# Start-up of the first projection: loading and splitting weight unit 0 and the first activation chunk in smaller pieces, with renumbered semaphore waits

A Trainium2 kernel in raw Bass, reviewed for correctness before it was run.

## The reference

~~~python
import math, functools
import jax, jax.numpy as jnp
from jax import lax
import numpy as np
D_MODEL = 1024
BATCH = 1
SEQ = 512
DEPTH = 1
DEC_BATCH = 1
DEC_SEQ = 256
PAST_LEN = 128
D_MIX = D_MODEL
D_ATT = D_MIX // 2
D_CONV = D_MIX - D_ATT
ATT_HEAD_DIM = 64
N_ATT_HEADS = D_ATT // (2 * ATT_HEAD_DIM)
N_MAPS = 2 * N_ATT_HEADS
V_HEAD_DIM = 2 * ATT_HEAD_DIM
CONV_WIDTH = 3
D_IN = 3 * D_ATT + 3 * D_CONV
Q_BLOCK = 128
NUM_BUCKETS = 32
MAX_DISTANCE = 128
N_GROUPS = 4
EXPERTS_PER_GROUP = 4
N_EXPERTS = N_GROUPS * EXPERTS_PER_GROUP
TOP_K_IN_GROUP = 2
D_EXPERT = 256
PLE_DIM = 256
EPS = 1e-6
kernel_name = "hymba_diffattn_shortconv_hmoe_encoder"
def rmsnorm(x, g):
    xf = x.astype(jnp.float32)
    y = xf * lax.rsqrt(jnp.mean(xf * xf, axis=-1, keepdims=True) + EPS)
    return (y * g.astype(jnp.float32)).astype(x.dtype)
def t5_bucket(rel):
    half = NUM_BUCKETS // 2
    max_exact = half // 2
    ret = (rel > 0).astype(jnp.int32) * half
    n = jnp.abs(rel)
    nf = jnp.maximum(n, 1).astype(jnp.float32)
    large = max_exact + (jnp.log(nf / max_exact) / math.log(MAX_DISTANCE / max_exact)
                         * (half - max_exact)).astype(jnp.int32)
    large = jnp.minimum(large, half - 1)
    return ret + jnp.where(n < max_exact, n, large)
def diff_attention(q, k, v, lam, rel_bias):
    B, _, S, d = q.shape
    nb = S // Q_BLOCK
    scale = 1.0 / math.sqrt(ATT_HEAD_DIM)
    q_blocks = q.reshape(B, N_MAPS, nb, Q_BLOCK, d).transpose(2, 0, 1, 3, 4)
    starts = jnp.arange(nb, dtype=jnp.int32) * Q_BLOCK
    k_pos = jnp.arange(S, dtype=jnp.int32)
    def one_block(args):
        qb, start = args
        q_pos = start + jnp.arange(Q_BLOCK, dtype=jnp.int32)
        bucket = t5_bucket(k_pos[None, :] - q_pos[:, None])
        bias = rel_bias[bucket].astype(jnp.float32).transpose(2, 0, 1)
        s = jnp.einsum('bhqd,bhkd->bhqk', qb, k).astype(jnp.float32) * scale + bias[None]
        p = jax.nn.softmax(s, axis=-1).reshape(B, N_ATT_HEADS, 2, Q_BLOCK, S)
        a = (p[:, :, 0] - lam * p[:, :, 1]).astype(v.dtype)
        return jnp.einsum('bhqk,bhkv->bhqv', a, v)
    o = lax.map(one_block, (q_blocks, starts))
    return o.transpose(1, 0, 3, 2, 4).reshape(B, S, N_ATT_HEADS, V_HEAD_DIM)
def short_conv3(h, w):
    hp = jnp.pad(h, ((0, 0), (1, 1), (0, 0)))
    return w[0] * hp[:, :-2] + w[1] * hp[:, 1:-1] + w[2] * hp[:, 2:]
def hier_moe(h, w_group, b_group, w_erouter, b_erouter, w_gate_up, w_down):
    B, S, D = h.shape
    t = h.reshape(B * S, D)
    g_logits = (t @ w_group + b_group).astype(jnp.float32)
    p_group = jax.nn.softmax(g_logits, axis=-1)
    g_idx = jnp.argmax(p_group, axis=-1)
    g_w = jnp.max(p_group, axis=-1)
    e_logits = (t @ w_erouter + b_erouter).astype(jnp.float32).reshape(-1, N_GROUPS, EXPERTS_PER_GROUP)
    e_sel = jnp.take_along_axis(e_logits, g_idx[:, None, None], axis=1)[:, 0]
    p_exp = jax.nn.softmax(e_sel, axis=-1)
    top_v, top_i = lax.top_k(p_exp, TOP_K_IN_GROUP)
    top_v = top_v / jnp.sum(top_v, axis=-1, keepdims=True)
    expert_id = g_idx[:, None] * EXPERTS_PER_GROUP + top_i
    combine = jnp.sum(jax.nn.one_hot(expert_id, N_EXPERTS, dtype=jnp.float32)
                      * (g_w[:, None] * top_v)[..., None], axis=1).astype(h.dtype)
    out = jnp.zeros_like(t)
    for e in range(N_EXPERTS):
        gu = t @ w_gate_up[e]
        y = (jax.nn.silu(gu[:, :D_EXPERT]) * gu[:, D_EXPERT:]) @ w_down[e]
        out = out + combine[:, e:e + 1] * y
    return out.reshape(B, S, D)
def encode(x, p, norm_mix, w_in, q_norm, k_norm, lambda_q1, lambda_k1, lambda_q2, lambda_k2,
           attn_sub_norm, conv_w, w_out, rel_bias, norm_ffn, w_group, b_group, w_erouter, b_erouter,
           w_gate_up, w_down, w_ple_proj, w_ple_gate, ple_norm):
    B, S, _ = x.shape
    for i in range(DEPTH):
        h = rmsnorm(x, norm_mix[i])
        z = h @ w_in[i]
        q, k, v, b_g, c_g, xc = jnp.split(
            z, [D_ATT, 2 * D_ATT, 3 * D_ATT, 3 * D_ATT + D_CONV, 3 * D_ATT + 2 * D_CONV], axis=-1)
        q = rmsnorm(q.reshape(B, S, N_MAPS, ATT_HEAD_DIM), q_norm[i]).transpose(0, 2, 1, 3)
        k = rmsnorm(k.reshape(B, S, N_MAPS, ATT_HEAD_DIM), k_norm[i]).transpose(0, 2, 1, 3)
        v = v.reshape(B, S, N_ATT_HEADS, V_HEAD_DIM).transpose(0, 2, 1, 3)
        lambda_init = 0.8 - 0.6 * math.exp(-0.3 * i)
        lam = (jnp.exp(jnp.sum(lambda_q1[i].astype(jnp.float32) * lambda_k1[i].astype(jnp.float32)))
               - jnp.exp(jnp.sum(lambda_q2[i].astype(jnp.float32) * lambda_k2[i].astype(jnp.float32)))
               + lambda_init)
        o_att = diff_attention(q, k, v, lam, rel_bias)
        o_att = (rmsnorm(o_att, attn_sub_norm[i]) * (1.0 - lambda_init)).reshape(B, S, D_ATT)
        o_conv = b_g * short_conv3(c_g * xc, conv_w[i])
        x = x + jnp.concatenate([o_att, o_conv], axis=-1) @ w_out[i]
        h = rmsnorm(x, norm_ffn[i])
        x = x + hier_moe(h, w_group[i], b_group[i], w_erouter[i], b_erouter[i], w_gate_up[i], w_down[i])
        e = rmsnorm(p[i] @ w_ple_proj[i], ple_norm[i])
        x = x + jax.nn.sigmoid(x @ w_ple_gate[i]) * e
    return x
def setup_inputs(seed: int = 0) -> dict:
    key = jax.random.key(seed)
    ks = jax.random.split(key, 26)
    f32 = jnp.float32
    nrm = lambda k, shape, s: jax.random.normal(k, shape, f32) * s
    gain = lambda k, shape: 1.0 + 0.02 * jax.random.normal(k, shape, f32)
    return {
        "x_prompt": nrm(ks[0], (BATCH, SEQ, D_MODEL), 1.0),
        "x_sample": nrm(ks[1], (DEC_BATCH, DEC_SEQ, D_MODEL), 1.0),
        "p_prompt": nrm(ks[2], (DEPTH, BATCH, SEQ, PLE_DIM), 1.0),
        "p_sample": nrm(ks[3], (DEPTH, DEC_BATCH, DEC_SEQ, PLE_DIM), 1.0),
        "norm_mix": gain(ks[4], (DEPTH, D_MODEL)),
        "w_in": nrm(ks[5], (DEPTH, D_MODEL, D_IN), D_MODEL ** -0.5),
        "q_norm": gain(ks[6], (DEPTH, ATT_HEAD_DIM)),
        "k_norm": gain(ks[7], (DEPTH, ATT_HEAD_DIM)),
        "lambda_q1": nrm(ks[8], (DEPTH, ATT_HEAD_DIM), 0.1),
        "lambda_k1": nrm(ks[9], (DEPTH, ATT_HEAD_DIM), 0.1),
        "lambda_q2": nrm(ks[10], (DEPTH, ATT_HEAD_DIM), 0.1),
        "lambda_k2": nrm(ks[11], (DEPTH, ATT_HEAD_DIM), 0.1),
        "attn_sub_norm": gain(ks[12], (DEPTH, V_HEAD_DIM)),
        "conv_w": nrm(ks[13], (DEPTH, CONV_WIDTH, D_CONV), CONV_WIDTH ** -0.5),
        "w_out": nrm(ks[14], (DEPTH, D_MIX, D_MODEL), D_MIX ** -0.5),
        "rel_bias": nrm(ks[15], (NUM_BUCKETS, N_MAPS), 0.1),
        "norm_ffn": gain(ks[16], (DEPTH, D_MODEL)),
        "w_group": nrm(ks[17], (DEPTH, D_MODEL, N_GROUPS), D_MODEL ** -0.5),
        "b_group": nrm(ks[18], (DEPTH, N_GROUPS), 0.01),
        "w_erouter": nrm(ks[19], (DEPTH, D_MODEL, N_EXPERTS), D_MODEL ** -0.5),
        "b_erouter": nrm(ks[20], (DEPTH, N_EXPERTS), 0.01),
        "w_gate_up": nrm(ks[21], (DEPTH, N_EXPERTS, D_MODEL, 2 * D_EXPERT), D_MODEL ** -0.5),
        "w_down": nrm(ks[22], (DEPTH, N_EXPERTS, D_EXPERT, D_MODEL), D_EXPERT ** -0.5),
        "w_ple_proj": nrm(ks[23], (DEPTH, PLE_DIM, D_MODEL), PLE_DIM ** -0.5),
        "w_ple_gate": nrm(ks[24], (DEPTH, D_MODEL, D_MODEL), D_MODEL ** -0.5),
        "ple_norm": gain(ks[25], (DEPTH, D_MODEL)),
    }
def reference(x_prompt, x_sample, p_prompt, p_sample, norm_mix, w_in, q_norm, k_norm,
              lambda_q1, lambda_k1, lambda_q2, lambda_k2, attn_sub_norm, conv_w, w_out, rel_bias,
              norm_ffn, w_group, b_group, w_erouter, b_erouter, w_gate_up, w_down,
              w_ple_proj, w_ple_gate, ple_norm):
    layer = functools.partial(
        encode, norm_mix=norm_mix, w_in=w_in, q_norm=q_norm, k_norm=k_norm,
        lambda_q1=lambda_q1, lambda_k1=lambda_k1, lambda_q2=lambda_q2, lambda_k2=lambda_k2,
        attn_sub_norm=attn_sub_norm, conv_w=conv_w, w_out=w_out, rel_bias=rel_bias,
        norm_ffn=norm_ffn, w_group=w_group, b_group=b_group, w_erouter=w_erouter,
        b_erouter=b_erouter, w_gate_up=w_gate_up, w_down=w_down,
        w_ple_proj=w_ple_proj, w_ple_gate=w_ple_gate, ple_norm=ple_norm)
    y_prompt = layer(x_prompt, p_prompt)
    y_sample = layer(x_sample, p_sample)
    return (y_prompt, y_sample)
_drawn_inputs = setup_inputs
def setup_inputs(seed=0):
    import zlib
    import numpy as np
    out = dict(_drawn_inputs(seed))
    spreads = {}
    factors = {'q_norm': 3.594,
     'k_norm': 2.901,
     'lambda_k1': 8.0,
     'lambda_q2': 8.0,
     'attn_sub_norm': 4.706,
     'norm_ffn': 2.847,
     'b_group': 6.245,
     'b_erouter': 5.25,
     'ple_norm': 7.369}
    for name, (base, spread) in spreads.items():
        noise = np.random.default_rng([zlib.crc32(name.encode()), seed]).standard_normal(out[name].shape)
        drawn = base * np.exp(spread * noise) if base else spread * noise
        out[name] = __import__('jax').numpy.asarray(drawn.astype(out[name].dtype))
    for name, factor in factors.items():
        out[name] = (out[name] * factor).astype(out[name].dtype)
    return out
~~~

## The kernel before

This version passed the check below.

Parts that the change does not touch are left out, as marked.

~~~python
from contextlib import ExitStack
import numpy as np
import concourse.bass as bass
from concourse import mybir
F32 = mybir.dt.float32
F32R = mybir.dt.float32r
F16 = mybir.dt.float16
I32 = mybir.dt.int32
U32 = mybir.dt.uint32
ALU = mybir.AluOpType
ACT = mybir.ActivationFunctionType
AX_X = mybir.AxisListType.X
P = 128
D = 1024
KD = D // P
SEQS = (512, 256)
TOK = sum(SEQS)
TILES = TOK // P
PROMPT_TILES = SEQS[0] // P
D_ATT = 512
HEADS = 4
MAPS = 2 * HEADS
HD = 64
VD = 128
BUCKETS = 32
MAX_DISTANCE = 128
G = 4
EPG = 4
E = G * EPG
DE = 256
PLE = 256
EPS = 1e-6
LAMBDA_INIT = 0.2
N = 512
ROUTES = G + E
PAIRS = 2 * TOK
OVER_TILES = PAIRS // (P + 1)
MOE_TILES = E + OVER_TILES
LOOP_TILE = E - 1
SKIP = 2048
LEVELS = TOK // P
COLS = 1 + LEVELS * E
MOE_ORDER = list(range(E))
CONV_B, X_B, GATE_B, Q_B, K_B, V_B = range(6)
IN_UNITS, OUT_UNITS, PLE_UNITS, MOE_UNITS, FIN_UNITS = 24, 8, 2, 6, 8
# ... lines 46 to 48 left out
WS = 8
RS = 6
GW = 896
REL = 1024
C_ID, C_J, C_DESC, C_D16, C_THR = 0, 128, 256, 260, 276
C_T = C_THR + LEVELS + 1
C_ONE, C_SEQ = C_T + E, C_T + 2 * E
L_IOTA, L_TOK = 0, P
L_N = L_TOK + 2 * TILES
SETS = OVER_TILES + 2
C_N = C_SEQ + SETS
# ... lines 60 to 79 left out
def build(nc, x, xT, pT, w_in, w_out, w_ple, w_moe, w_gate, w_route, gains, cols, rows, rel_bias,
          consts, counts, hot, late, zeros, y_prompt, y_sample):
    bias_dram = nc.dram_tensor("bias_table", (MAPS, REL), F32, kind="Internal").ap()
    h2_dram = nc.dram_tensor("h2_rows", (TOK, D), F32, kind="Internal").ap()
    x2_dram = nc.dram_tensor("x2_rows", (TOK, D), F32, kind="Internal").ap()
    y_dram = nc.dram_tensor("moe_rows", (PAIRS, D), F32, kind="Internal").ap()
    ctx = ExitStack()
    with ctx:
        base = 16512
        sizes = dict(W=WS * 8192, RAW=RS * 4096, A=49152, R1=12288, R2=12288, R3=12288, R4=12288,
                     TMP=8192, X=7168, S=9568)
# ... lines 91 to 102 left out
        W = sb("w_split", [P, WS, 2, 2, N], F32R, "W")
        RAW = sb("w_raw", [P, RS, 2, N], F32, "RAW")
# ... lines 105 to 250 left out
        bank = [ctx.enter_context(nc.psum_tensor(f"bank{i}", [P, N], F32)) for i in range(8)]
        def sem(name):
            return ctx.enter_context(nc.semaphore(name))
# ... lines 254 to 340 left out
        LAST = E - 1
        LATE = MOE_ORDER[LAST - 2]
        assert MOE_ORDER[LAST - 1] == LATE + 1
        PIECES = [((2 * (i % 2), 0, N), (2 * (i % 2) + 1, N, D)) for i in range(TILES - 1)] + [
            ((2, 0, N), (3, N, N + N // 2), (1, N + N // 2, D))]
        PICKS = (0, 1, 2, 0, 3, 4, 5)
        PICK_OF = (0, 1, 2, 4, 5, 6)
        CONSUMED = [(1, j) for j in range(4)] + [(2, j) for j in range(4)] + [(1, 4), (1, 5)]
# ... lines 349 to 351 left out
        STREAM = [u for u in CONSUMED if u[0] > 1] + [(LAST + 1, g) for g in range(FIN_UNITS)]
        AT = {u: k for k, u in enumerate(STREAM)}
        WSLOT = {(1, j): 2 + (j + 2) % 6 for j in range(6)}
# ... lines 355 to 378 left out
        def moe_hi(unit, sets=None):
# ... lines 380 to 384 left out
            w_free(nc.scalar, unit)
            nc.scalar.activation(W[:, WSLOT[unit], 0], src, ACT.Copy).then_inc(hi_done, 1)
        def moe_lo(unit):
            nc.vector.wait_ge(hi_done, MOE0 + AT[unit] + 1)
            slot = WSLOT[unit]
            nc.vector.tensor_tensor(W[:, slot, 1], moe_raw(unit)[0], f(W[:, slot, 0]),
                                    ALU.subtract).then_inc(lo_done, 1)
        def raw(u):
            return RAW[:, u % RS], raw_ld[u % RS], u // RS + 1
        def split_hi(u):
            src, loaded, n = raw(u)
            nc.scalar.wait_ge(loaded, 16 * n)
            nc.scalar.activation(W[:, u % WS, 0], src, ACT.Copy).then_inc(hi_done, 1)
        def split_lo(u):
            nc.vector.wait_ge(hi_done, u + 1)
            nc.vector.tensor_tensor(W[:, u % WS, 1], raw(u)[0], f(W[:, u % WS, 0]),
                                    ALU.subtract).then_inc(lo_done, 1)
        def three(out, hi, lo, whi, wlo, first, last):
            nc.tensor.matmul(out, hi, whi, start=first, stop=False)
# ... lines 404 to 409 left out
        TJ = {Q_B: 0, K_B: 6}
# ... lines 411 to 413 left out
        def across(out, i, k, w, first, last):
            for c in range(*span(i)[0].indices(4)):
# ... lines 416 to 423 left out
                nc.tensor.matmul(o_, w[:, 0, k % 2, tk(c)], xl, start=False, stop=False)
                ins = nc.tensor.matmul(o_, w[:, 1, k % 2, tk(c)], xh, start=False, stop=last and done)
            return ins
        def keys(i):
            return (0, SEQS[0]) if i < PROMPT_TILES else (SEQS[0], SEQS[1])
        ITEMS = [(0, 0), (0, 1), (1, 0), (2, 0), (3, 0), (1, 1), (2, 1), (3, 1)] + [
            (h, i) for i in range(2, TILES) for h in range(HEADS)]
        NI = len(ITEMS)
        VP = PROMPT_TILES
        V_AT = {1 + j: j for j in range(4)}
        LATE_UNITS = {2 + j: OUT0 + 4 + j for j in range(4)}
        LAST_ITEM = [max(w for w in range(NI) if ITEMS[w][1] == i) for i in range(TILES)]
        O_AT = {LAST_ITEM[i] + 2: i for i in range(TILES)}
        CONV_AT = {**{5: (0, 0), 6: (0, 1)},
                   **{9 + 4 * i + half: (i + 1, half) for i in range(4) for half in range(2)}}
        ATT_AT = {7 + 4 * i + half: (i, half) for i in range(TILES - 1) for half in range(2)}
        STAT_AT = {9 + 4 * i: i for i in range(4)}
        H2_AT = {10 + 4 * i: i for i in range(4)}
        SPLIT_AT = {7 + 4 * i: i + 1 for i in range(5)}
        PLE_BANK = ((5, 6), (1, 2), (5, 6), (1, 2), (5, 6), (3, 4))
        ROUTE_AT = {13 + 4 * i: i for i in range(3)}
        TOP_AT = {14 + 4 * i + part: (i, part) for i in range(3) for part in range(3)}
        FIRST_HI = (0, 1, 3, 2)
        block = ctx.enter_context(nc.Block())
        @block.sync
        def _(sp):
            def unit(src, u):
                dst, loaded, _ = raw(u)
                if u >= RS:
                    sp.wait_ge(lo_done, u - RS + 1)
                sp.dma_start(dst, src).then_inc(loaded, 16)
            def x_row(i):
                if i >= 3:
                    sp.wait_ge(a_xq, i - 2)
                elif i == 2:
                    sp.wait_ge(a_xh, 4)
                sp.dma_start(xrow[i % 3][:], x[tk(i)]).then_inc(xrow_ld[i % 3], 16)
            def toeplitz(h):
                src = bass.AP(bias_dram.tensor, 2 * h * REL + 1,
                              [[1, P], [REL, 2], [1, GW]])
                sp.dma_start(toep[h][:], src).then_inc(toep_ld[h], 16)
            sp.dma_start(xTr[0][:, 0], xT[0, :, 0]).then_inc(part_ld[0], 16)
            sp.dma_start(RAW[:, 0, 0], w_in[0][:, 0]).then_inc(raw_ld[0], 16)
            sp.dma_start(RAW[:, 0, 1], w_in[0][:, 1]).then_inc(xrow_ld[1], 16)
            sp.dma_start(xTr[0][:, 1], xT[0, :, 1]).then_inc(xrow_ld[2], 16)
            for j in range(1, 4):
                sp.dma_start(xTr[j][:], xT[j]).then_inc(part_ld[j], 16)
                unit(w_in[j], j)
            for i in range(3):
                x_row(i)
            for u in range(4, PLE0):
                if u == 6:
                    for i in range(3, TILES):
                        x_row(i)
                unit(w_in[u] if u < OUT0 else w_out[u - OUT0], u)
                if u == 8:
                    sp.wait_ge(a_b, 2)
                    sp.dma_start(bias_dram, bias_sb[:]).then_inc(b_st, 16)
                if u == 20:
                    sp.dma_start(cl[:], late).then_inc(late_ld, 16)
                    for j in range(2):
                        sp.dma_start(y_dram[j * TOK:j * TOK + P], zeros).then_inc(late_ld, 16)
                    sp.wait_ge(b_st, 16)
                    sp.wait_ge(a_xq, TILES)
                    toeplitz(0)
            sp.wait_ge(pe_acc, TILES * V_B + VP)
            for h in range(1, HEADS):
                toeplitz(h)
            sp.wait_ge(pe_acc, 36)
            sp.dma_start(gain2[:], gains[1]).then_inc(gain2_ld, 16)
            def x_again(i):
                if i == 0:
                    sp.wait_ge(lo_done, PLE0 - 1)
                else:
                    sp.wait_ge(d_x2, 2 * i)
# ... lines 499 to 515 left out
            def moe_unit(unit):
# ... lines 517 to 522 left out
                if t > 4:
                    last_use = (t - 3, j) if j < 6 else (t - 1, j - 6)
                    sp.wait_ge(lo_done, MOE0 + AT[last_use] + 1)
                sp.dma_start(dst, src).then_inc(loaded, 16)
            for i in range(1, TILES):
# ... lines 528 to 540 left out
            for j in range(4, 6):
                sp.wait_ge(lo_done, MOE0 + j - RS + 1)
                sp.dma_start(RAW[:, (MOE0 + j) % RS], w_moe[E - 1, j]).then_inc(lp_ld[j], 16)
            store_h2(TILES - 2)
            sp.wait_ge(pe_wo, 2 * TILES - 1)
# ... lines 546 to 558 left out
            def set_unit(src, j):
                sp.dma_start(RAW[:, (MOE0 + j) % RS], src[j]).then_inc(lp_ld[j], 16)
            n = sp.value_load(trips[0:1, 0:1], min_val=1, max_val=OVER_TILES + 1)
            src = expert(0)
# ... lines 563 to 594 left out
            def x2_again(i):
                sp.wait_ge(lo_done, MOE0 + AT[(LAST - 1 if i < 4 else LAST), i] + 1)
                sp.dma_start(x2[i][:], x2_dram[tk(i)]).then_inc(room_ld[i], 16)
            def pick(q):
# ... lines 599 to 602 left out
            def pick_first(half):
                c = slice(half * N, (half + 1) * N)
                for j, buf in ((0, ga), (1, gb)):
                    sp.dma_start(buf[1][:, c], y_dram[j * TOK:j * TOK + P, c]).then_inc(part_ld[half], 16)
            x2_again(0)
            sp.wait_ge(y_st[0], 16 * 6)
            sp.wait_ge(y_st[1], 16 * 7)
            sp.wait_ge(lp_done, 1)
            sp.wait_ge(lo_done, MOE0 + AT[LAST - 1, 5] + 1)
            for half in range(2):
                pick_first(half)
# ... lines 614 to 641 left out
        def _(pool):
# ... lines 643 to 681 left out
            def fetch(buf, rows_, loaded):
                pool.indirect_dma_start(buf[:], None, h2_dram,
                                        bass.IndirectOffsetOnAxis(ap=rows_, axis=0),
                                        bounds_check=TOK - 1, oob_is_err=False).then_inc(loaded, 16)
            def put(buf, rows_, stored):
                pool.indirect_dma_start(y_dram, bass.IndirectOffsetOnAxis(ap=rows_, axis=0),
# ... lines 688 to 719 left out
            with pool.Fori(0, n) as i:
                pool.wait_ge(lp_ay, i * 2 + 2)
                pool.sem_inc(g_go, 1)
                put(yb[0], now_d[:], lp_st)
                pool.wait_ge(lp_st, i * 16 + 16)
                pool.sem_inc(lp_free, 1)
                pool.tensor_copy(now_d[:], dst_u[:, bass.ds(column(i), 1)]).then_inc(g_now, 1)
                pool.tensor_copy(now_u[:], src_u[:, bass.ds(column(i + 1), 1)]).then_inc(g_now, 1)
                pool.wait_ge(g_now, i * 2 + 4)
                pool.wait_ge(lp_xg, i * 16 + 32)
                pool.wait_ge(lp_xt, i * 2 + 4)
                pool.sem_inc(g_go, 1)
                fetch(xg[0], now_u[:], lp_xg)
            pool.sem_inc(lp_done, 1)
            for t in range(1, LAST + 1):
                if t + 3 <= LAST:
                    gather_x(t + 3)
                pool.wait_ge(a_y, 2 * t)
                if t == LAST - 1:
                    for half in range(2):
                        pool.wait_ge(part_ld[half], 48)
                put(yb[t % 2], dst_u[:, t:t + 1], y_st[t % 2])
            pool.wait_ge(lp_xg, n * 16 + 32)
            pool.sem_inc(g_go, 1)
            pool.wait_ge(a_ple, 3 * TILES)
            inv_root(e_ssq[:], TILES, EPS).then_inc(g_es, 1)
        @block.scalar
        def _(act):
            act.dma_start(colv[:, 0:15 + 2 * KD], cols).then_inc(gain_ld, 16)
            def x_hi(k):
                if k == 1:
                    act.wait_ge(xrow_ld[2], 16)
                elif k % 2 == 0:
                    act.wait_ge(part_ld[k // 2], 16)
                act.activation(hTp[:, 0, k], xTr[k // 2][:, k % 2, 0:SEQS[0]], ACT.Copy,
                               scale=colv[:, 23 + k:24 + k]).then_inc(a_xh, 1)
            def x_hi_sample(k):
                act.activation(hTs[:, 0, k], xTr[k // 2][:, k % 2, SEQS[0]:TOK], ACT.Copy,
                               scale=colv[:, 23 + k:24 + k]).then_inc(a_xh, 1)
            def x_square(i):
                act.wait_ge(xrow_ld[i % 3], 16 * (i // 3 + 1 + (i % 3 > 0)))
                act.activation(xrow[i % 3][:], xrow[i % 3][:], ACT.Square, scale=D ** -0.5,
                               accum_out=x_rstd[:, i:i + 1]).then_inc(a_xq, 1)
            def table(func, c):
                act.activation(tabs[:, c:c + 1], eps[:], func)
            act.wait_ge(dch, 1)
            table(ACT.Sqrt, 0)
            act.wait_ge(gain_ld, 16)
            x_hi(0)
            act.wait_ge(raw_ld[0], 16)
            act.activation(W[:, 0, 0, 0], RAW[:, 0, 0], ACT.Copy).then_inc(a_xh, 1)
            x_hi_sample(0)
            x_hi(1)
            act.wait_ge(xrow_ld[1], 16)
            act.activation(W[:, 0, 0, 1], RAW[:, 0, 1], ACT.Copy).then_inc(hi_done, 1)
            x_hi_sample(1)
            for j in range(1, 4):
                for k in (2 * j, 2 * j + 1):
                    x_hi(k)
                    x_hi_sample(k)
                split_hi(j)
            act.dma_start(cst[:], consts).then_inc(c_ld, 16)
            act.dma_start(halves16[:], counts).then_inc(c_ld, 16)
            act.dma_start(lamv[:], rows[:, 0:4 * HD]).then_inc(c_ld, 16)
            act.dma_start(bias_row[:], rows[:, 4 * HD:4 * HD + ROUTES]).then_inc(c_ld, 16)
            act.dma_start(relb[0:BUCKETS, :], rel_bias).then_inc(c_ld, 16)
            act.dma_start(hot_sb[:], hot).then_inc(c_ld, 16)
            act.dma_start(wr[:], w_route).then_inc(c_ld, 16)
            for i in range(3):
                x_square(i)
            split_hi(4)
            split_hi(5)
            for i in range(3, TILES):
                x_square(i)
            split_hi(6)
            split_hi(7)
            act.wait_ge(g_xr, 2)
            def exps(w):
                nk = keys(ITEMS[w][1])[1]
                for m in range(2):
                    act.wait_ge(d_s, 2 * w + m + 1)
# ... lines 801 to 803 left out
            def next_unit(b, i):
                u = 4 * (b + 1) + i
                if b > CONV_B and i < 4:
                    slot_free(act, u)
                    split_hi(u)
# ... lines 809 to 813 left out
            for b in range(6):
                for i in range(TILES if b < V_B else VP):
                    n = TILES * b + i
                    if b == CONV_B:
                        act.wait_ge(pe_acc, n + 1)
                        cs, ts, sample = span(i)
                        act.activation(cT[:, cs, ts], bank[n][:].rearrange("p (c t) -> p c t", c=1 + sample),
                                       ACT.Copy).then_inc(acc_free[n % 3], 1)
                    elif b == X_B and i == 1:
                        act.wait_ge(pe_b, 3)
                        for func, dst in ((ACT.Square, rs2), (ACT.Copy, rs)):
                            for q in range(2):
                                act.activation(dst[q][:], bank[3 + q][:, 0:SEQS[q]], func).then_inc(a_b, 1)
                    elif b in (Q_B, K_B):
                        r = n - TILES * Q_B
# ... lines 829 to 844 left out
                if b == CONV_B:
                    for half in range(2):
                        act.wait_ge(pe_b, half + 1)
                        act.activation(bias_sb[:, half * N:(half + 1) * N], bank[6 + half][0:MAPS],
                                       ACT.Copy, scale=-1.0).then_inc(a_b, 1)
                    act.wait_ge(dch, 4)
                    act.activation(lam[:, 0:2], lam[:, 0:2], ACT.Exp).then_inc(a_lam, 1)
            def evac_aT(w):
                nk = keys(ITEMS[w][1])[1]
                act.wait_ge(pe_at, w + 1)
                if w >= 2:
                    act.wait_ge(pe_o, w - 1)
                act.activation(aT[w % 2][:, 0:nk], bank[7][:, 0:nk], ACT.Copy).then_inc(a_at, 1)
            def o_out(w):
                h, i = ITEMS[w]
# ... lines 860 to 862 left out
                if i >= 3:
                    act.wait_ge(pe_ot, i - 2)
                act.activation(o_tok[i % 3][:, h * VD:(h + 1) * VD], o_, ACT.Copy, scale=z).then_inc(a_o, 1)
                if w >= 1:
                    act.wait_ge(a_o, 2 * w)
                act.activation(ojunk[:], o_, ACT.Square, scale=z,
                               accum_out=o_ssq[:, c:c + 1]).then_inc(a_o, 1)
            def mix_hi(i):
# ... lines 871 to 873 left out
                act.activation(mixA[i % 2][0][:], bank[7][:].rearrange("p (k t) -> p k t", k=4),
                               ACT.Copy, scale=gs[:]).then_inc(a_mix, 1)
            def split_conv_hi(i):
                if i >= 2:
                    act.wait_ge(pe_wo, 2 * (i - 2) + 2)
                act.activation(conv_hi[i % 2][:], gc[i], ACT.Copy).then_inc(a_mixc, 1)
            def x2_stats(i):
                ss = x2_ssq[:, i:i + 1]
                act.wait_ge(d_x2, 2 * i + 2)
                if i == 0:
                    act.wait_ge(lo_done, PLE0)
                elif i >= 2:
                    act.wait_ge(h_st[i % 2], 16 * (i // 2))
                act.activation(h2[i % 2][:], x2[i][:], ACT.Square, scale=D ** -0.5,
                               accum_out=ss).then_inc(a_x2, 1)
            def x2T_out(i, half, b=7):
                act.wait_ge(pe_h2, 2 * i + half + 1)
                if i == 0:
                    act.wait_ge(lo_done, PLE0)
                elif half == 0:
                    act.wait_ge(pe_r, i)
                act.activation(x2Ts[i][:, 4 * half:4 * half + 4], bank[b][:].rearrange(
                    "p (k t) -> p k t", k=4), ACT.Copy).then_inc(a_h2, 1)
            for w in range(1, NI + 1):
                if w - 1 in O_AT:
# ... lines 899 to 920 left out
            def first_hi(j):
                slot_free(act, MOE0 + WSLOT[1, j] - 2)
                _, loaded, k = raw(MOE0 + j)
                act.wait_ge(loaded, 16 * k)
                act.activation(W[:, WSLOT[1, j], 0], first_raw[j][:], ACT.Copy).then_inc(lp_hi, 1)
            def last_stats(half):
                c = slice(half * N, (half + 1) * N)
# ... lines 928 to 938 left out
            act.wait_ge(p_ld, 16)
            act.activation(pTs[0][:], p_raw[:], ACT.Copy).then_inc(a_p, 1)
            first_hi(0)
            first_hi(1)
# ... lines 943 to 953 left out
            def ple_out(i):
                for half in range(2):
                    act.wait_ge(pe_ple, 2 * i + half + 1)
                    act.activation(ple[i][:, half * N:(half + 1) * N], bank[PLE_BANK[i][half]][:],
                                   ACT.Copy).then_inc(a_ple, 1)
            act.wait_ge(d_p, 1)
            ple_out(0)
# ... lines 961 to 987 left out
            def y_out(t):
# ... lines 989 to 992 left out
                for half in range(2):
                    act.wait_ge(pe_y, 2 * t - 1 + half)
                    act.activation(yb[t % 2][:, half], bank[4 + half][:], ACT.Copy).then_inc(a_y, 1)
            def loop_hi(i, j):
                act.wait_ge(lp_ld[j], i * 16 + 16)
                act.activation(W[:, WSLOT[1, j], 0], RAW[:, (MOE0 + j) % RS], ACT.Copy).then_inc(lp_hi, 1)
            for half in range(2):
                act.wait_ge(lp_xt, half + 1)
# ... lines 1001 to 1007 left out
            with act.Fori(0, n) as i:
# ... lines 1009 to 1014 left out
                act.activation(act32[:], bank[3][:, 0:DE].rearrange("p (k t) -> p k t", k=2),
                               ACT.Copy).then_inc(lp_aat, 1)
                loop_hi(i, 3)
                act.wait_ge(lp_free, i + 1)
                for half in range(2):
                    act.wait_ge(lp_y, i * 2 + (half + 1))
                    act.activation(yb[0][:, half], bank[4 + half][:], ACT.Copy).then_inc(lp_ay, 1)
                for half in range(2):
                    act.wait_ge(lp_xt, i * 2 + (half + 3))
# ... lines 1024 to 1032 left out
            act.activation(act_first[:], bank[3][:, 0:DE].rearrange("p (k t) -> p k t", k=2),
                           ACT.Copy).then_inc(a_aT2, 1)
            moe_hi((3, 2))
            def ple_square(i):
# ... lines 1037 to 1061 left out
            def x3T_hi(i, halves=(0, 1)):
                for half in halves:
                    act.wait_ge(pe_x3, 2 * i + half + 1)
                    act.activation(x3T[i % 2][0][:, 4 * half:4 * half + 4], bank[6 + half][:].rearrange(
                        "p (k t) -> p k t", k=4), ACT.Copy).then_inc(a_x3, 1)
            act.wait_ge(pe_late, 1)
            act.activation(late_hotT[:], bank[7][:, 0:2 * P].rearrange("p (e t) -> p e t", e=2),
                           ACT.Copy).then_inc(a_late, 1)
            actT_hi(LAST)
            for g in range(2):
                moe_hi((LAST + 1, g))
            ple_square(3)
            y_out(LAST)
            for g in range(2, 4):
                moe_hi((LAST + 1, g))
            for half in range(2):
                x3T_hi(0, (half,))
                moe_hi((LAST + 1, 4 + half))
            for g in range(6, FIN_UNITS):
                moe_hi((LAST + 1, g))
            table(ACT.Sigmoid, 5)
            ple_square(4)
            ple_square(5)
            act.wait_ge(y_st[0], 16 * 7)
            for i in range(TILES):
                if i + 1 < TILES:
                    x3T_hi(i + 1)
                for q, (b, c0, c1) in enumerate(PIECES[i]):
                    act.wait_ge(pe_g, 2 * i + q + 1)
                    if i >= 1:
                        act.wait_ge(d_out, 2 * (i - 1) + c0 // N + 1)
                    act.activation(sig[:, c0:c1], bank[b][:, 0:c1 - c0], ACT.Sigmoid).then_inc(a_g2, 1)
        @block.vector
        def _(dve):
            steps = [0]
            def link(ins):
                steps[0] += 1
                ins.then_inc(dch, 1)
                dve.wait_ge(dch, steps[0])
            link(dve.memset(eps[:], EPS))
            link(dve.memset(warm[:], 0.0))
            def x_lo(k):
                dve.wait_ge(a_xh, 2 * k + 2 if k else 1)
                dve.scalar_tensor_tensor(out=hTp[:, 1, k], in0=xTr[k // 2][:, k % 2, 0:SEQS[0]],
                                         scalar=colv[:, 23 + k:24 + k], in1=f(hTp[:, 0, k]),
                                         op0=ALU.mult, op1=ALU.subtract).then_inc(d_xl, 1)
            def x_lo_sample(k):
                dve.wait_ge(a_xh, 2 * k + 3)
                dve.scalar_tensor_tensor(out=hTs[:, 1, k], in0=xTr[k // 2][:, k % 2, SEQS[0]:TOK],
                                         scalar=colv[:, 23 + k:24 + k], in1=f(hTs[:, 0, k]),
                                         op0=ALU.mult, op1=ALU.subtract).then_inc(d_xl, 1)
            dve.wait_ge(gain_ld, 16)
            x_lo(0)
            dve.wait_ge(a_xh, 2)
            dve.tensor_tensor(W[:, 0, 1, 0], RAW[:, 0, 0], f(W[:, 0, 0, 0]),
                              ALU.subtract).then_inc(d_xl, 1)
            x_lo_sample(0)
            x_lo(1)
            dve.wait_ge(hi_done, 1)
            dve.tensor_tensor(W[:, 0, 1, 1], RAW[:, 0, 1], f(W[:, 0, 0, 1]),
                              ALU.subtract).then_inc(lo_done, 1)
            x_lo_sample(1)
            for j in range(1, 4):
                for k in (2 * j, 2 * j + 1):
                    x_lo(k)
                    x_lo_sample(k)
                split_lo(j)
            for u in range(4, 8):
                split_lo(u)
            dve.wait_ge(c_ld, 16 * 7)
            for j in range(2):
                ins = dve.tensor_tensor_reduce(lamv[:, 2 * j * HD:(2 * j + 1) * HD],
                                               lamv[:, 2 * j * HD:(2 * j + 1) * HD],
                                               lamv[:, (2 * j + 1) * HD:(2 * j + 2) * HD], 1.0, 0.0,
                                               ALU.mult, ALU.add, lam[:, j:j + 1])
                link(ins)
            link(dve.tensor_scalar(gs[:], colv[:, 2:3], (1.0 - LAMBDA_INIT) * VD ** 0.5, None, ALU.mult))
            link(dve.tensor_tensor(wr[:], wr[:], colv[:, 15:15 + KD].unsqueeze(2).broadcast_to(
                [P, KD, ROUTES]), ALU.mult))
            def tbank(m):
                return bank[3 + m % 4][:].rearrange("p (k t) -> p k t", k=4)
            def conv(i, n):
                cs, ts, sample = span(i)
                c_ = cT[:, cs, ts]
                wide = [1 + sample, SEQS[sample]]
                if i == 0:
                    dve.wait_ge(a_b, 6)
# ... lines 1149 to 1215 left out
            def split_conv_lo(i):
                dve.wait_ge(a_mixc, i + 1)
                dve.tensor_tensor(conv_lo[i][:], gc[i], f(conv_hi[i % 2][:]),
                                  ALU.subtract).then_inc(d_mixc, 1)
            for b in range(6):
                for i in range(TILES if b < V_B else VP):
# ... lines 1222 to 1264 left out
            def mix_lo(i):
                dve.wait_ge(a_mix, i + 1)
                dve.scalar_tensor_tensor(out=mixA[i % 2][1][:],
                                         in0=bank[7][:].rearrange("p (k t) -> p k t", k=4),
                                         scalar=gs[:], in1=f(mixA[i % 2][0][:]),
                                         op0=ALU.mult, op1=ALU.subtract).then_inc(d_mix, 1)
            def x2_sum(i, half):
                c = slice(half * N, (half + 1) * N)
# ... lines 1273 to 1390 left out
            dve.wait_ge(a_p, 1)
            dve.tensor_tensor(pTs[1][:], p_raw[:], f(pTs[0][:]), ALU.subtract).then_inc(d_p, 1)
            def last_gain(half):
                c = slice(half * N, (half + 1) * N)
# ... lines 1395 to 1420 left out
            dve.tensor_tensor(r_ge[:], r_lg[:, :, 0:G], bc(r_gm[:].unsqueeze(2), [TILES, G]),
                              ALU.subtract).then_inc(d_lg, 1)
            dve.tensor_tensor(r_e2[:], r_m2[:], r_m1[:], ALU.subtract).then_inc(d_lg, 1)
            dve.wait_ge(pe_tab, 1)
            main, over = slice(1, E + 1), slice(E + 1, COLS)
# ... lines 1426 to 1431 left out
            def first_lo(j):
                dve.wait_ge(lp_hi, FIRST_HI.index(j) + 1)
                dve.tensor_tensor(W[:, WSLOT[1, j], 1], first_raw[j][:], f(W[:, WSLOT[1, j], 0]),
                                  ALU.subtract).then_inc(lp_lo, 1)
            no, nl = SETS, LEVELS + 1
            dve.wait_ge(pe_rk, 2)
# ... lines 1438 to 1489 left out
            def loop_lo(k, j):
                dve.wait_ge(lp_hi, k)
                dve.tensor_tensor(W[:, WSLOT[1, j], 1], RAW[:, (MOE0 + j) % RS], f(W[:, WSLOT[1, j], 0]),
                                  ALU.subtract).then_inc(lp_lo, 1)
            for half in range(2):
                dve.wait_ge(lp_axt, half + 1)
# ... lines 1496 to 1560 left out
            def x3_first(half):
                if half == 0:
                    dve.wait_ge(room_ld[0], 16 * 6)
                dve.wait_ge(part_ld[half], 48)
                h_ = slice(half * N, (half + 1) * N)
                link(dve.scalar_tensor_tensor(out=ga[1][:, h_], in0=ga[1][:, h_], scalar=wgt[:, 0:1],
# ... lines 1567 to 1585 left out
            def x3T_lo(i, halves=(0, 1)):
                for half in halves:
                    dve.wait_ge(a_x3, 2 * i + half + 1)
                    dve.tensor_tensor(x3T[i % 2][1][:, 4 * half:4 * half + 4],
                                      bank[6 + half][:].rearrange("p (k t) -> p k t", k=4),
                                      f(x3T[i % 2][0][:, 4 * half:4 * half + 4]),
                                      ALU.subtract).then_inc(d_x3t, 1)
            def ple_gain(i):
                dve.wait_ge(a_ple, 2 * TILES + i + 1)
# ... lines 1595 to 1631 left out
        def _(pe):
# ... lines 1633 to 1677 left out
            def out_part(i, half, ks, hi, lo):
                for k in ks:
                    u = OUT0 + 4 * half + k // 2
                    if i == 0 and k % 2 == 0:
                        pe.wait_ge(lo_done, u + 1)
                    w = W[:, u % WS]
                    ins = three(bank[1 + half][:], hi[:, k % 4], lo[:, k % 4],
                                w[:, 0, k % 2], w[:, 1, k % 2], k == 0, k == KD - 1)
                    if k == KD - 1:
                        ins.then_inc(pe_wo, 1)
                    elif i == TILES - 1 and k % 2:
                        ins.then_inc(w_used, 1)
            def conv_part(i, half, ks=range(4)):
                pe.wait_ge(d_mixc, i + 1)
                if i >= 1:
                    pe.wait_ge(d_x2, 2 * (i - 1) + half + 1)
                out_part(i, half, ks, conv_hi[i % 2], conv_lo[i])
            def att_part(i, half, ks=range(4, KD)):
                pe.wait_ge(d_mix, i + 1)
                out_part(i, half, ks, *mixA[i % 2])
            pe.wait_ge(dch, 2)
            for _ in range(10):
                pe.matmul(bank[7][:], warm[:, 0:P], warm[:, P:5 * P], start=True, stop=True)
            w = W[:, 0]
            pe.wait_ge(a_xh, 2)
            pe.matmul(bank[0][:], w[:, 0, 0, tk(0)], hTp[:, 0, 0], start=True, stop=False)
            pe.wait_ge(d_xl, 1)
            pe.matmul(bank[0][:], w[:, 0, 0, tk(0)], hTp[:, 1, 0], start=False, stop=False)
            pe.wait_ge(d_xl, 2)
            pe.matmul(bank[0][:], w[:, 1, 0, tk(0)], hTp[:, 0, 0], start=False, stop=False)
            for u, i, ks in ([(0, i, (k,)) for k in range(2) for i in range(TILES)]
                             + [(u, i, (2 * u, 2 * u + 1)) for u in range(1, 4) for i in range(TILES)]):
                    for k in ks:
                        if i == k == 0:
                            continue
                        if i == 0:
                            pe.wait_ge(d_xl, 2 * k + 2)
                            if k > 0:
                                pe.wait_ge(lo_done, u + 1)
                        elif i == PROMPT_TILES:
                            pe.wait_ge(d_xl, 2 * k + 3)
                        ins = across(bank[i], i, k, W[:, u], k == 0, k == KD - 1)
                    if u == 3:
                        ins.then_inc(pe_acc, 1)
                    elif i == TILES - 1 and k % 2:
                        ins.then_inc(w_used, 1)
            pe.wait_ge(c_ld, 16 * 7)
            for half in range(2):
                pe.matmul(bank[6 + half][0:MAPS], relb[0:BUCKETS, :], hot_sb[:, half * N:(half + 1) * N],
                          start=True, stop=True).then_inc(pe_b, 1)
            def project(b, i, ks):
                n = TILES * b + i
                if ks[0] == 0 and n >= 3:
                    pe.wait_ge(acc_free[n % 3], n // 3)
                h_, q = parts(i)
                for k in ks:
                    u = 4 * b + k // 2
                    if i == 0 and k % 2 == 0:
                        pe.wait_ge(lo_done, u + 1)
                    w = W[:, u % WS]
                    if b in (X_B, GATE_B):
                        ins = across(bank[n % 3], i, k, w, k == 0, k == KD - 1)
                    else:
                        ins = three(bank[n % 3][:], h_[:, 0, k, tk(q)], h_[:, 1, k, tk(q)],
                                    w[:, 0, k % 2], w[:, 1, k % 2], k == 0, k == KD - 1)
                    if k == KD - 1:
                        ins.then_inc(pe_acc, 1)
                    elif i == TILES - 1 and k % 2:
                        ins.then_inc(w_used, 1)
            for b in range(1, 6):
                for i in range(TILES if b < V_B else VP):
# ... lines 1749 to 1842 left out
            def ple_proj(i, halves=(0, 1), ks=(0, 1)):
                for half in halves:
                    u = PLE0 + half
                    if i == 0:
                        pe.wait_ge(lo_done, u + 1)
                    elif i == 1:
                        pe.wait_ge(d_x2, 2 * (TILES - 1) + half + 1)
# ... lines 1850 to 1929 left out
            def unit_split(t, j):
                if t == 1:
                    pe.wait_ge(lp_lo, n * 4 + (j + 1))
                else:
                    pe.wait_ge(lo_done, MOE0 + AT[t, j] + 1)
            def gate_up(t, js):
                for j in js:
# ... lines 1937 to 2010 left out
            def gate(i, q):
# ... lines 2012 to 2017 left out
                for k in range(KD):
# ... lines 2019 to 2023 left out
                    if i == 0 and k % 2 == 0:
                        pe.wait_ge(lo_done, MOE0 + AT[LAST + 1, g] + 1)
                    w = W[:, WSLOT[LAST + 1, g]]
                    ins = three(bank[b][:, 0:c1 - c0], x3T[i % 2][0][:, k], x3T[i % 2][1][:, k],
# ... lines 2028 to 2041 left out
def kernel(**inputs):
# ... lines 2043 to 2083 left out
    for name, arr in data.items():
        arr = np.ascontiguousarray(arr)
        arrays[f"in_{name}"] = arr
        args[name] = nc.dram_tensor(f"in_{name}", arr.shape, mybir.dt.from_np(arr.dtype),
                                    kind="ExternalInput").ap()
    for name, s in (("y_prompt", SEQS[0]), ("y_sample", SEQS[1])):
        args[name] = nc.dram_tensor(f"out_{name}", (s, D), F32, kind="ExternalOutput").ap()
# ... lines 2091 to 2095 left out
~~~

## The change

The change lets TensorE start its first real matmul sooner. The first contraction chunk is loaded as the prompt columns of `xTr[0][:, 0]` and the first 128 weight columns, with the other weight columns and the sample tokens behind them. ScalarE and VectorE split the weight chunk in the same two pieces, so column block 0 can run while the rest is still arriving. The extra loads borrow `xrow_ld[0]` and `xrow_ld[2]`, and the later waits on `a_xh`, `d_xl` and `xrow_ld` move up to match.

~~~diff
--- before.py
+++ after.py
@@ -461,10 +461,12 @@
             def toeplitz(h):
                 src = bass.AP(bias_dram.tensor, 2 * h * REL + 1,
                               [[1, P], [REL, 2], [1, GW]])
                 sp.dma_start(toep[h][:], src).then_inc(toep_ld[h], 16)
-            sp.dma_start(xTr[0][:, 0], xT[0, :, 0]).then_inc(part_ld[0], 16)
-            sp.dma_start(RAW[:, 0, 0], w_in[0][:, 0]).then_inc(raw_ld[0], 16)
+            sp.dma_start(xTr[0][:, 0, 0:SEQS[0]], xT[0, :, 0, 0:SEQS[0]]).then_inc(part_ld[0], 16)
+            sp.dma_start(RAW[:, 0, 0, 0:P], w_in[0][:, 0, 0:P]).then_inc(raw_ld[0], 16)
+            sp.dma_start(RAW[:, 0, 0, P:N], w_in[0][:, 0, P:N]).then_inc(xrow_ld[0], 16)
+            sp.dma_start(xTr[0][:, 0, SEQS[0]:TOK], xT[0, :, 0, SEQS[0]:TOK]).then_inc(xrow_ld[2], 16)
             sp.dma_start(RAW[:, 0, 1], w_in[0][:, 1]).then_inc(xrow_ld[1], 16)
             sp.dma_start(xTr[0][:, 1], xT[0, :, 1]).then_inc(xrow_ld[2], 16)
             for j in range(1, 4):
                 sp.dma_start(xTr[j][:], xT[j]).then_inc(part_ld[j], 16)
@@ -746,19 +748,17 @@
         @block.scalar
         def _(act):
             act.dma_start(colv[:, 0:15 + 2 * KD], cols).then_inc(gain_ld, 16)
             def x_hi(k):
-                if k == 1:
-                    act.wait_ge(xrow_ld[2], 16)
-                elif k % 2 == 0:
+                if k % 2 == 0:
                     act.wait_ge(part_ld[k // 2], 16)
                 act.activation(hTp[:, 0, k], xTr[k // 2][:, k % 2, 0:SEQS[0]], ACT.Copy,
                                scale=colv[:, 23 + k:24 + k]).then_inc(a_xh, 1)
             def x_hi_sample(k):
                 act.activation(hTs[:, 0, k], xTr[k // 2][:, k % 2, SEQS[0]:TOK], ACT.Copy,
                                scale=colv[:, 23 + k:24 + k]).then_inc(a_xh, 1)
             def x_square(i):
-                act.wait_ge(xrow_ld[i % 3], 16 * (i // 3 + 1 + (i % 3 > 0)))
+                act.wait_ge(xrow_ld[i % 3], 16 * (i // 3 + 2 + (i % 3 == 2)))
                 act.activation(xrow[i % 3][:], xrow[i % 3][:], ACT.Square, scale=D ** -0.5,
                                accum_out=x_rstd[:, i:i + 1]).then_inc(a_xq, 1)
             def table(func, c):
                 act.activation(tabs[:, c:c + 1], eps[:], func)
@@ -766,9 +766,12 @@
             table(ACT.Sqrt, 0)
             act.wait_ge(gain_ld, 16)
             x_hi(0)
             act.wait_ge(raw_ld[0], 16)
-            act.activation(W[:, 0, 0, 0], RAW[:, 0, 0], ACT.Copy).then_inc(a_xh, 1)
+            act.activation(W[:, 0, 0, 0, 0:P], RAW[:, 0, 0, 0:P], ACT.Copy).then_inc(a_xh, 1)
+            act.wait_ge(xrow_ld[0], 16)
+            act.activation(W[:, 0, 0, 0, P:N], RAW[:, 0, 0, P:N], ACT.Copy).then_inc(a_xh, 1)
+            act.wait_ge(xrow_ld[2], 32)
             x_hi_sample(0)
             x_hi(1)
             act.wait_ge(xrow_ld[1], 16)
             act.activation(W[:, 0, 0, 1], RAW[:, 0, 1], ACT.Copy).then_inc(hi_done, 1)
@@ -1100,21 +1103,24 @@
                 dve.wait_ge(dch, steps[0])
             link(dve.memset(eps[:], EPS))
             link(dve.memset(warm[:], 0.0))
             def x_lo(k):
-                dve.wait_ge(a_xh, 2 * k + 2 if k else 1)
+                dve.wait_ge(a_xh, 2 * k + 3 if k else 1)
                 dve.scalar_tensor_tensor(out=hTp[:, 1, k], in0=xTr[k // 2][:, k % 2, 0:SEQS[0]],
                                          scalar=colv[:, 23 + k:24 + k], in1=f(hTp[:, 0, k]),
                                          op0=ALU.mult, op1=ALU.subtract).then_inc(d_xl, 1)
             def x_lo_sample(k):
-                dve.wait_ge(a_xh, 2 * k + 3)
+                dve.wait_ge(a_xh, 2 * k + 4)
                 dve.scalar_tensor_tensor(out=hTs[:, 1, k], in0=xTr[k // 2][:, k % 2, SEQS[0]:TOK],
                                          scalar=colv[:, 23 + k:24 + k], in1=f(hTs[:, 0, k]),
                                          op0=ALU.mult, op1=ALU.subtract).then_inc(d_xl, 1)
             dve.wait_ge(gain_ld, 16)
             x_lo(0)
             dve.wait_ge(a_xh, 2)
-            dve.tensor_tensor(W[:, 0, 1, 0], RAW[:, 0, 0], f(W[:, 0, 0, 0]),
+            dve.tensor_tensor(W[:, 0, 1, 0, 0:P], RAW[:, 0, 0, 0:P], f(W[:, 0, 0, 0, 0:P]),
+                              ALU.subtract).then_inc(d_xl, 1)
+            dve.wait_ge(a_xh, 3)
+            dve.tensor_tensor(W[:, 0, 1, 0, P:N], RAW[:, 0, 0, P:N], f(W[:, 0, 0, 0, P:N]),
                               ALU.subtract).then_inc(d_xl, 1)
             x_lo_sample(0)
             x_lo(1)
             dve.wait_ge(hi_done, 1)
@@ -1710,13 +1716,14 @@
                     for k in ks:
                         if i == k == 0:
                             continue
                         if i == 0:
-                            pe.wait_ge(d_xl, 2 * k + 2)
-                            if k > 0:
-                                pe.wait_ge(lo_done, u + 1)
+                            pe.wait_ge(d_xl, 2 * k + 3)
+                            pe.wait_ge(lo_done, u + 1)
+                        elif i == 1 and k == 0:
+                            pe.wait_ge(d_xl, 3)
                         elif i == PROMPT_TILES:
-                            pe.wait_ge(d_xl, 2 * k + 3)
+                            pe.wait_ge(d_xl, 2 * k + 4)
                         ins = across(bank[i], i, k, W[:, u], k == 0, k == KD - 1)
                     if u == 3:
                         ins.then_inc(pe_acc, 1)
                     elif i == TILES - 1 and k % 2:
~~~

## The check

The check is the build for the chip, then a run in the instruction-level simulator with its race detector on. The run must end, and the outputs must be finite and agree with the reference within bounds. The ways it can end:

A. it passes
B. a data race: two accesses to the same memory (SBUF, PSUM or DRAM) that nothing orders, a PSUM bank conflict among them
C. a semaphore race: a wait that different increments can meet, or an increment or clear that is not ordered with a wait and can change what the wait sees
D. deadlock or hang: instructions wait on each other for ever, whether the build finds the cycle, the simulator stops, or the run times out
E. NaN or inf turns up in an output or on the way
F. wrong values: finite, but they differ from the reference by more than the check allows
G. a read of memory that was never written or still holds another tile's data, or an access out of bounds
H. the build refuses the kernel: no space, an operand or instruction that the hardware rules do not allow, or a check of the builder such as low-precision accumulation
I. the chip stops the program with an error

## The review, before the run

**`xrow_ld` sharing (most doubtful).**
- `xrow_ld[0]` now gets 16 from `RAW[:, 0, 0, P:N]` and later 16 from `x_row(0)`.
- ScalarE waits for 16 before splitting P:N. Nothing makes `x_row(0)` wait for that.
- The Trainium skill, "DMA: Bandwidth & Descriptors", warns that two transfers in flight on one semaphore can fill each other's count.
- The passing version had the same shape on `xrow_ld[1]`. `RAW[:, 0, 1]` came first, and `x_row(1)` followed on the same SP stream with no wait between, because `unit` waits only for `u >= RS`. ScalarE waited for 16 there too.
- The check accepted that case. The new one has the same issuing engine, 128 partitions on both sides, and a comparable run of DMAs between the two.

`xrow_ld[2]` gets 16 from the sample columns and 16 from `xTr[0][:, 1]`. The only early wait is `act.wait_ge(xrow_ld[2], 32)`, which needs both. `x_row(2)` still waits for `a_xh` 4. That value is now `x_hi_sample(0)`, which follows the wait for 32 in ScalarE's program, so the third increment cannot meet that wait.

**`x_square` thresholds.** `16 * (i // 3 + 2 + (i % 3 == 2))` gives 32, 32, 48, 48, 48, 64 for i = 0..5. The totals posted are:
- slot 0: 16 + 16 = 32, then 48;
- slot 1: 32, then 48;
- slot 2: 32 + 16 = 48, then 64.

Each wait needs every increment up to its own row. Rows 3 to 5 are held by `a_xq`.

**`a_xh`.** The order is `x_hi(0)` = 1, weights 0:P = 2, weights P:N = 3, sample(0) = 4, `x_hi(1)` = 5, sample(1) = 6. In general `x_hi(k)` = 2k+3 for k ≥ 1 and sample(k) = 2k+4. `x_lo` waits for 1 or 2k+3, and `x_lo_sample` for 2k+4. The two weight residuals wait for 2 and 3. All match.

**`d_xl`.** The order is `x_lo(0)` = 1, low 0:P = 2, low P:N = 3, sample(0) = 4, then `x_lo(k)` = 2k+3 and sample(k) = 2k+4. TensorE's waits against these:
- Block 0, k=0 uses only `tk(0)`, columns 0:128, after `a_xh` 2, `d_xl` 1 and `d_xl` 2.
- Block 1, k=0 waits for `d_xl` 3, which also covers the high half because VectorE waited for `a_xh` 3. Blocks 2 and 3 follow in program order.
- Block 4 waits for 2k+4.
- Dropping `if k > 0` changes nothing, since `i == k == 0` has already continued.

**Loads seen by readers.**
- `x_hi(1)` has lost its own wait, but the wait for 32 precedes it on ScalarE.
- For the opening loads, VectorE reads `xTr` and `RAW` only after the `a_xh` or `hi_done` count that follows ScalarE's load wait.

**Overlap of pieces.** DMA, ScalarE, VectorE and TensorE now work on one unit at once. Their ranges are disjoint: 0:P against P:N, and prompt columns against sample columns.

**Reuse.** `hi_done`, `lo_done` and `w_used` keep their counts, so slot 0 of `W` and `RAW` is freed as before. `part_ld[0]` still gets one early 16, so its later wait for 48 holds.

**Deadlock.** SP issues all six opening loads before its first wait. `a_xh` 4 depends only on those loads, `gain_ld` and `dch`. No cycle.

**Operands.** The slices are 2-D with a contiguous last dimension, and the smallest run is 512 bytes. F32R outputs are as before. Every element of the chunk is loaded and split exactly once.

**Numerics.** The elementwise split is cut by columns, and the accumulation order in each bank is unchanged.

**Remaining doubt.** An omitted line could wait on a total of `a_xh`, `d_xl` or `xrow_ld`, whose ends rose by one increment. None of the lines shown does, apart from those counted above.

The least trusted place is the unguarded `x_row(0)` behind `act.wait_ge(xrow_ld[0], 16)`.

Chances: A 89%, B 3%, C 4%, D 1%, E 0.5%, F 1%, G 0.5%, H 0.7%, I 0.3%.
Forecast: A.

## The result

The version failed with a semaphore race.

~~~text
SemaphoreRace: SP (I-272) increments semaphore 128:x_part_loaded0 from 16 to 32 and is not ordered after Activation (I-1098)'s wait for it >= 16, which can be met by SP (I-262) (incremented it to 16) and also by this update: on hardware the wait may pass after either.
~~~

## The repair

A later version passed the same check. Against the failing version:

~~~diff
--- before.py
+++ after.py
@@ -449,20 +449,22 @@
         def _(sp):
             def unit(src, u):
                 dst, loaded, _ = raw(u)
                 if u >= RS:
                     sp.wait_ge(lo_done, u - RS + 1)
                 sp.dma_start(dst, src).then_inc(loaded, 16)
             def x_row(i):
                 if i >= 3:
                     sp.wait_ge(a_xq, i - 2)
+                elif i == 0:
+                    sp.wait_ge(a_xh, 3)
                 elif i == 2:
-                    sp.wait_ge(a_xh, 4)
+                    sp.wait_ge(a_xh, 5)
                 sp.dma_start(xrow[i % 3][:], x[tk(i)]).then_inc(xrow_ld[i % 3], 16)
             def toeplitz(h):
                 src = bass.AP(bias_dram.tensor, 2 * h * REL + 1,
                               [[1, P], [REL, 2], [1, GW]])
                 sp.dma_start(toep[h][:], src).then_inc(toep_ld[h], 16)
             sp.dma_start(xTr[0][:, 0, 0:SEQS[0]], xT[0, :, 0, 0:SEQS[0]]).then_inc(part_ld[0], 16)
             sp.dma_start(RAW[:, 0, 0, 0:P], w_in[0][:, 0, 0:P]).then_inc(raw_ld[0], 16)
             sp.dma_start(RAW[:, 0, 0, P:N], w_in[0][:, 0, P:N]).then_inc(xrow_ld[0], 16)
             sp.dma_start(xTr[0][:, 0, SEQS[0]:TOK], xT[0, :, 0, SEQS[0]:TOK]).then_inc(xrow_ld[2], 16)
@@ -758,22 +760,22 @@
                                scale=colv[:, 23 + k:24 + k]).then_inc(a_xh, 1)
             def x_square(i):
                 act.wait_ge(xrow_ld[i % 3], 16 * (i // 3 + 2 + (i % 3 == 2)))
                 act.activation(xrow[i % 3][:], xrow[i % 3][:], ACT.Square, scale=D ** -0.5,
                                accum_out=x_rstd[:, i:i + 1]).then_inc(a_xq, 1)
             def table(func, c):
                 act.activation(tabs[:, c:c + 1], eps[:], func)
             act.wait_ge(dch, 1)
             table(ACT.Sqrt, 0)
+            act.wait_ge(raw_ld[0], 16)
+            act.activation(W[:, 0, 0, 0, 0:P], RAW[:, 0, 0, 0:P], ACT.Copy).then_inc(a_xh, 1)
             act.wait_ge(gain_ld, 16)
             x_hi(0)
-            act.wait_ge(raw_ld[0], 16)
-            act.activation(W[:, 0, 0, 0, 0:P], RAW[:, 0, 0, 0:P], ACT.Copy).then_inc(a_xh, 1)
             act.wait_ge(xrow_ld[0], 16)
             act.activation(W[:, 0, 0, 0, P:N], RAW[:, 0, 0, P:N], ACT.Copy).then_inc(a_xh, 1)
             act.wait_ge(xrow_ld[2], 32)
             x_hi_sample(0)
             x_hi(1)
             act.wait_ge(xrow_ld[1], 16)
             act.activation(W[:, 0, 0, 1], RAW[:, 0, 1], ACT.Copy).then_inc(hi_done, 1)
             x_hi_sample(1)
             for j in range(1, 4):
@@ -1098,32 +1100,32 @@
         def _(dve):
             steps = [0]
             def link(ins):
                 steps[0] += 1
                 ins.then_inc(dch, 1)
                 dve.wait_ge(dch, steps[0])
             link(dve.memset(eps[:], EPS))
             link(dve.memset(warm[:], 0.0))
             def x_lo(k):
-                dve.wait_ge(a_xh, 2 * k + 3 if k else 1)
+                dve.wait_ge(a_xh, 2 * k + 3 if k else 2)
                 dve.scalar_tensor_tensor(out=hTp[:, 1, k], in0=xTr[k // 2][:, k % 2, 0:SEQS[0]],
                                          scalar=colv[:, 23 + k:24 + k], in1=f(hTp[:, 0, k]),
                                          op0=ALU.mult, op1=ALU.subtract).then_inc(d_xl, 1)
             def x_lo_sample(k):
                 dve.wait_ge(a_xh, 2 * k + 4)
                 dve.scalar_tensor_tensor(out=hTs[:, 1, k], in0=xTr[k // 2][:, k % 2, SEQS[0]:TOK],
                                          scalar=colv[:, 23 + k:24 + k], in1=f(hTs[:, 0, k]),
                                          op0=ALU.mult, op1=ALU.subtract).then_inc(d_xl, 1)
             dve.wait_ge(gain_ld, 16)
-            x_lo(0)
-            dve.wait_ge(a_xh, 2)
+            dve.wait_ge(a_xh, 1)
             dve.tensor_tensor(W[:, 0, 1, 0, 0:P], RAW[:, 0, 0, 0:P], f(W[:, 0, 0, 0, 0:P]),
                               ALU.subtract).then_inc(d_xl, 1)
+            x_lo(0)
             dve.wait_ge(a_xh, 3)
             dve.tensor_tensor(W[:, 0, 1, 0, P:N], RAW[:, 0, 0, P:N], f(W[:, 0, 0, 0, P:N]),
                               ALU.subtract).then_inc(d_xl, 1)
             x_lo_sample(0)
             x_lo(1)
             dve.wait_ge(hi_done, 1)
             dve.tensor_tensor(W[:, 0, 1, 1], RAW[:, 0, 1], f(W[:, 0, 0, 1]),
                               ALU.subtract).then_inc(lo_done, 1)
             x_lo_sample(1)
@@ -1702,21 +1704,21 @@
                 pe.wait_ge(d_mix, i + 1)
                 out_part(i, half, ks, *mixA[i % 2])
             pe.wait_ge(dch, 2)
             for _ in range(10):
                 pe.matmul(bank[7][:], warm[:, 0:P], warm[:, P:5 * P], start=True, stop=True)
             w = W[:, 0]
             pe.wait_ge(a_xh, 2)
             pe.matmul(bank[0][:], w[:, 0, 0, tk(0)], hTp[:, 0, 0], start=True, stop=False)
             pe.wait_ge(d_xl, 1)
+            pe.matmul(bank[0][:], w[:, 1, 0, tk(0)], hTp[:, 0, 0], start=False, stop=False)
+            pe.wait_ge(d_xl, 2)
             pe.matmul(bank[0][:], w[:, 0, 0, tk(0)], hTp[:, 1, 0], start=False, stop=False)
-            pe.wait_ge(d_xl, 2)
-            pe.matmul(bank[0][:], w[:, 1, 0, tk(0)], hTp[:, 0, 0], start=False, stop=False)
             for u, i, ks in ([(0, i, (k,)) for k in range(2) for i in range(TILES)]
                              + [(u, i, (2 * u, 2 * u + 1)) for u in range(1, 4) for i in range(TILES)]):
                     for k in ks:
                         if i == k == 0:
                             continue
                         if i == 0:
                             pe.wait_ge(d_xl, 2 * k + 3)
                             pe.wait_ge(lo_done, u + 1)
                         elif i == 1 and k == 0:
~~~

## Which parts matter

Each of these was run through the same check:

- only the part of the repair at lines 458 to 459 (from `elif i == 2:`) of the failing version: passed the check
- only the part of the repair at lines 767 to 770 (from `act.wait_ge(gain_ld, 16)`) of the failing version: failed with a data race ("RaceCondition: Single-core race (core 0) / READ(h_T_prompt_51) without proper synchronization with prior op WRITE(h_T_prompt_51) which is Activation instruction #4, but this READ is only synchronized with Activation instructions through #3. / Prior Instruction I-1096 : ACT Activation wait:S[part_loaded0]>=16 out=[dt.float32r@h_T_prompt_51_set:[[8192, 128], [1, 512]]] in=[dt.float32@x_T0_53_set:[[1536, 128], [1, 512]], 0, dt.float32@colv_230_set+23:[[32, 128], [1, 1]], 0] func=ActivationFunctionType.Copy  update:S[act_x_hi]++1")
- only the part of the repair at lines 1107 to 1107 (from `dve.wait_ge(a_xh, 2 * k + 3 if k else 1)`) of the failing version: failed with a semaphore race, as before
- only the part of the repair at lines 1117 to 1121 (from `x_lo(0)`) of the failing version: failed with a data race ("RaceCondition: Single-core race (core 0) / READ(w_raw_50) without proper synchronization with prior op WRITE(w_raw_50) that updates raw_loaded0 to 16, but this READ only waited on raw_loaded0 >= 0. The prior op is SDMA packets on HWDGE queue of SP (qSPDynamicHW) engines 0,1,2,3,4,5,6,7,8,9,10,11,12,13,14,15 (#1 on engine 0). / Prior Instruction I-261 :  SP DMACopy out=[dt.float32@w_raw_50_set:[[6144, 128], [1, 128]]] in=[dt.float32@in_w_in_set:[[1024, 128], [1, 128]]] queue=qSPDynamicHW mode=Copy oob_is_err=True cce_op=AluOpType.bypass single_packet=Fals")
- only the part of the repair at lines 1711 to 1713 (from `pe.matmul(bank[0][:], w[:, 0, 0, tk(0)], hTp[:, 1, 0], start=False, st`) of the failing version: failed with a data race ("RaceCondition: Single-core race (core 0) / READ(w_split_49) without proper synchronization with prior op WRITE(w_split_49) which is DVE instruction #4, but this READ is only synchronized with DVE instructions through #3. / Prior Instruction I-2357 : DVE TensorTensor wait:S[act_x_hi]>=2 out=[dt.float32r@w_split_49_set+1024:[[16384, 128], [1, 128]]] in=[dt.float32@w_raw_50_set:[[6144, 128], [1, 128]], dt.float32@w_split_49_set:[[16384, 128], [1, 128]]] op=AluOpType.subtract  update:S[dve_x_lo]++1")

## Why

**The fault.** The change borrows `xrow_ld[0]` for an early load. Two DMAs then raise it, and the wait between them cannot tell which one met it.

- Early: `sp.dma_start(RAW[:, 0, 0, P:N], w_in[0][:, 0, P:N]).then_inc(xrow_ld[0], 16)`.
- Later: `x_row(0)`, whose DMA also does `.then_inc(xrow_ld[i % 3], 16)`. In `x_row`, only `i >= 3` and `i == 2` have a wait.
- Waiter: `act.wait_ge(xrow_ld[0], 16)` before ScalarE splits columns P:N.

**Matching the message.** In one of the part runs I-261 is the load of `RAW[:, 0, 0, 0:P]`: it writes `w_raw_50` with 128 columns and updates `raw_loaded0`. The part tried there leaves the SP code as it was.
- I-262 is therefore the P:N load.
- I-263, I-264 and I-265 are the three opening loads after it.
- The loop over j = 1..3 issues two loads per trip, I-266 to I-271.
- I-272 is then `x_row(0)`, with no SP wait anywhere before it.

So `x_part_loaded0` is `xrow_ld[0]`. I-1098 is the P:N split, the only ScalarE wait shown for 16 on that semaphore, since every `x_square` wait is now 32 or more. SP can issue I-272 while ScalarE has not passed that wait, so the wait could be met by I-262 or with I-272's help.

**The repair.** The cure is at lines 458 to 459, and that part alone passed the check. The effective line is `elif i == 0: sp.wait_ge(a_xh, 3)`. In ScalarE's order, `x_hi(0)` makes `a_xh` 1, the 0:P split makes it 2 and the P:N split makes it 3. At 3, ScalarE has passed its wait and finished its read. Only then does SP issue `x_row(0)`. This is real order, not a silenced check.

The same part raises the wait of `x_row(2)` from 4 to 5. By the count, 4 is `x_hi_sample(0)`, which already follows `act.wait_ge(xrow_ld[2], 32)`, so 4 looks sufficient. Keeping 4 beside the new wait is not run.

**Unrelated parts.** The other hunks move the 0:P weight split ahead of `x_hi(0)`, and make VectorE and TensorE follow. They swap the meaning of `a_xh` 1 and 2 and of `d_xl` 1 and 2, so they belong together.
- Line 1107 alone left the semaphore race as it was.
- Lines 767 to 770 alone raced on `h_T_prompt`: `x_lo(0)` still waited for `a_xh` 1, which had become the weight split.
- Lines 1117 to 1121 alone read `w_raw_50` after `a_xh` 1, which was still `x_hi(0)`.
- Lines 1711 to 1713 alone read `w_split_49` after `d_xl` 1, which was still `x_lo(0)`.

**Why `xrow_ld[1]` passes.** `RAW[:, 0, 1]` and `x_row(1)` share `xrow_ld[1]`, and even in the repaired version SP does not wait for ScalarE's `act.wait_ge(xrow_ld[1], 16)`. A likely reason is that ScalarE has by then waited on `xrow_ld[2]` for `xTr[0][:, 1]`. SP issued that load on the same queue after `RAW[:, 0, 1]`. If both use all 16 engines, the count on `xrow_ld[1]` is already 16 when ScalarE arrives, so `x_row(1)` cannot be what meets the wait.

For `xrow_ld[0]` nothing of the kind holds. ScalarE's earlier waits on SP loads, `part_ld[0]` and `raw_ld[0]`, belong to DMAs issued before the P:N load. No run isolates the rule the checker applies, so this remains inference.

## On a chip

Possibly: the Trainium skill ("DMA: Bandwidth & Descriptors") says a wait shared by two DMAs in flight can pass on the later one's early engine completions, observed on trn2 as stale partitions, and here ScalarE would then split stale weights in columns P:N. Some engine would have to finish `x_row(0)` before another finished the P:N load, with nine DMAs between them on the queue, so it may be rare. No chip run is shown.

## The review in hindsight

The review named the exact place, "the unguarded `x_row(0)` behind `act.wait_ge(xrow_ld[0], 16)`", and cited the matching warning. It then gave C 4% and forecast A.

The step that went wrong is "The passing version had the same shape on `xrow_ld[1]`". It compared the SP side of the two cases and the value that ScalarE waits for, and did not compare what ScalarE had already waited for. In the passing version `x_hi(1)` waits on `xrow_ld[2]` before the wait on `xrow_ld[1]`, and that semaphore is raised by a load issued after `RAW[:, 0, 1]`. Before `act.wait_ge(xrow_ld[0], 16)`, ScalarE's waits on SP loads are all for loads issued earlier than the P:N load. The phrase "a comparable run of DMAs between the two" measures distance, not order.

A second sign stood in the code. `x_row(2)` already carried `sp.wait_ge(a_xh, 4)`, which holds it back until ScalarE has passed the early wait on its borrowed semaphore. The review relied on that guard for slot 2, yet accepted slot 0 without one.

Its counts for `a_xh`, `d_xl` and the `x_square` thresholds were right. The repair of lines 458 to 459 alone passed with them unchanged.

## What to carry to other kernels

When a change borrows a semaphore for an early DMA, find the next increment of that semaphore that the first wait does not count, and name the wait that holds it back until the first waiter has passed or the early DMA's full count has landed, or the earlier wait on the waiter's engine by which the first wait's count is already met. Program order and many DMAs in between are not such an order; here the check refused them, and a wait on the consumer's own counter before the second DMA passed. Before excusing a case because a similar one was accepted, compare the waits that come before it on the waiter's engine as well as on the issuer's.
